# Mixer: output projection and residual add of the previous chunk moved earlier in the turn, with their semaphore waits regrouped

A Trainium2 kernel in raw Bass, reviewed for correctness before it was run.

## The reference

~~~python
import jax
import jax.numpy as jnp
from jax import lax
import numpy as np
D_MODEL = 1024
BATCH = 1
SEQ = 1024
DEPTH = 2
N_EVEN = (DEPTH + 1) // 2
N_ODD = DEPTH // 2
HEAD_DIM = 64
ATTN_HEADS = D_MODEL // (2 * HEAD_DIM)
ATTN_KV_HEADS = max(1, ATTN_HEADS // 4)
WINDOW = 128
ATTN_BLOCK = 128
SSM_D_INNER = D_MODEL // 2
SSM_HEAD_DIM = 64
SSM_HEADS = SSM_D_INNER // SSM_HEAD_DIM
SSM_GROUPS = 2
SSM_D_STATE = 128
SSM_CONV = 4
SSM_CHUNK = 128
SSM_CONV_CH = SSM_D_INNER + 2 * SSM_GROUPS * SSM_D_STATE
Q_COLS = ATTN_HEADS * HEAD_DIM
KV_COLS = ATTN_KV_HEADS * HEAD_DIM
MIX_WIDTH = Q_COLS + SSM_D_INNER
IN_COLS = Q_COLS + 2 * KV_COLS + SSM_D_INNER + SSM_CONV_CH + SSM_HEADS
CONV_CH = D_MODEL
CONV_KERNEL = 31
MOE_GROUPS = 4
MOE_EXPERTS_PER_GROUP = 8
MOE_EXPERTS = MOE_GROUPS * MOE_EXPERTS_PER_GROUP
MOE_TOP_K = 2
EXPERT_FF = D_MODEL // 2
MOE_BLOCK = 128
RMS_EPS = 1e-6
LN_EPS = 1e-5
kernel_name = 'hybrid_swa_ssd_conformer_hmoe'
def rms_norm(x, g):
    xf = x.astype(jnp.float32)
    y = xf * lax.rsqrt(jnp.mean(xf * xf, axis=-1, keepdims=True) + RMS_EPS)
    return (y * g.astype(jnp.float32)).astype(x.dtype)
def layer_norm(x, g, b):
    xf = x.astype(jnp.float32)
    mu = jnp.mean(xf, axis=-1, keepdims=True)
    var = jnp.mean(jnp.square(xf - mu), axis=-1, keepdims=True)
    y = (xf - mu) * lax.rsqrt(var + LN_EPS)
    return (y * g.astype(jnp.float32) + b.astype(jnp.float32)).astype(x.dtype)
def causal_depthwise_conv(x, w, b):
    k_width, ch = w.shape
    y = lax.conv_general_dilated(
        x, w[:, None, :].astype(x.dtype), window_strides=(1,), padding=[(k_width - 1, 0)],
        dimension_numbers=('NWC', 'WIO', 'NWC'), feature_group_count=ch)
    return y + b.astype(x.dtype)
def sliding_window_sink_attention(q, k, v, sinks):
    bsz, seq, n_heads, dh = q.shape
    n_kv = k.shape[2]
    rep = n_heads // n_kv
    blk = ATTN_BLOCK
    nb = seq // blk
    qb = q.reshape(bsz, nb, blk, n_kv, rep, dh)
    kb = k.reshape(bsz, nb, blk, n_kv, dh)
    vb = v.reshape(bsz, nb, blk, n_kv, dh)
    pad = ((0, 0), (1, 0), (0, 0), (0, 0), (0, 0))
    kk = jnp.concatenate([jnp.pad(kb, pad)[:, :-1], kb], axis=2)
    vv = jnp.concatenate([jnp.pad(vb, pad)[:, :-1], vb], axis=2)
    s = jnp.einsum('bnqkgd,bnskd->bnkgqs', qb, kk).astype(jnp.float32) * (dh ** -0.5)
    qi = jnp.arange(blk)[:, None]
    kj = jnp.arange(2 * blk)[None, :]
    rel = qi + blk - kj
    band = (rel >= 0) & (rel < WINDOW)
    real_key = (jnp.arange(nb)[:, None, None] > 0) | (kj >= blk)[None]
    mask = band[None] & real_key
    s = jnp.where(mask[None, :, None, None], s, -jnp.inf)
    sink = sinks.astype(jnp.float32).reshape(n_kv, rep)[None, None, :, :, None, None]
    m = jnp.maximum(jnp.max(s, axis=-1, keepdims=True), sink)
    p = jnp.exp(s - m)
    denom = jnp.sum(p, axis=-1, keepdims=True) + jnp.exp(sink - m)
    probs = (p / denom).astype(v.dtype)
    o = jnp.einsum('bnkgqs,bnskd->bnqkgd', probs, vv)
    return o.reshape(bsz, seq, n_heads * dh)
def ssd_chunked_scan(x, dt, a_coef, bm, cm):
    bsz, seq, n_heads, hp = x.shape
    n_groups, n_state = bm.shape[2], bm.shape[3]
    r = n_heads // n_groups
    lc = SSM_CHUNK
    nc = seq // lc
    xc = (x.astype(jnp.float32) * dt[..., None]).reshape(bsz, nc, lc, n_groups, r, hp)
    ac = (dt * a_coef).reshape(bsz, nc, lc, n_groups, r)
    bc = bm.astype(jnp.float32).reshape(bsz, nc, lc, n_groups, n_state)
    cc = cm.astype(jnp.float32).reshape(bsz, nc, lc, n_groups, n_state)
    a_cum = jnp.cumsum(ac, axis=2)
    seg = a_cum[:, :, :, None] - a_cum[:, :, None, :]
    tril = jnp.tril(jnp.ones((lc, lc), dtype=bool))[None, None, :, :, None, None]
    decay = jnp.exp(jnp.where(tril, seg, -jnp.inf))
    cb = jnp.einsum('bclgn,bcsgn->bclsg', cc, bc)
    y_diag = jnp.einsum('bclsgr,bcsgrp->bclgrp', cb[..., None] * decay, xc)
    decay_to_end = jnp.exp(a_cum[:, :, -1:] - a_cum)
    states = jnp.einsum('bclgn,bclgrp->bcgrpn', bc, decay_to_end[..., None] * xc)
    chunk_decay = jnp.exp(a_cum[:, :, -1])
    def step(h, inp):
        st, dec = inp
        return h * dec[..., None, None] + st, h
    h0 = jnp.zeros((bsz, n_groups, r, hp, n_state), jnp.float32)
    _, h_in = lax.scan(step, h0, (jnp.swapaxes(states, 0, 1), jnp.swapaxes(chunk_decay, 0, 1)))
    h_in = jnp.swapaxes(h_in, 0, 1)
    y_off = jnp.einsum('bclgn,bcgrpn->bclgrp', cc, h_in) * jnp.exp(a_cum)[..., None]
    return (y_diag + y_off).reshape(bsz, seq, n_heads, hp)
def mamba2_heads(z, xbc, dt, conv_w, conv_b, dt_bias, a_log, d_skip, out_norm_g):
    bsz, seq, _ = z.shape
    xbc = jax.nn.silu(causal_depthwise_conv(xbc, conv_w, conv_b))
    xs, bm, cm = jnp.split(xbc, [SSM_D_INNER, SSM_D_INNER + SSM_GROUPS * SSM_D_STATE], axis=-1)
    dt = jax.nn.softplus(dt.astype(jnp.float32) + dt_bias.astype(jnp.float32))
    a_coef = -jnp.exp(a_log.astype(jnp.float32))
    xh = xs.reshape(bsz, seq, SSM_HEADS, SSM_HEAD_DIM)
    y = ssd_chunked_scan(xh, dt, a_coef,
                         bm.reshape(bsz, seq, SSM_GROUPS, SSM_D_STATE),
                         cm.reshape(bsz, seq, SSM_GROUPS, SSM_D_STATE))
    y = y + d_skip.astype(jnp.float32)[:, None] * xh.astype(jnp.float32)
    y = y.reshape(bsz, seq, SSM_D_INNER) * jax.nn.silu(z.astype(jnp.float32))
    return rms_norm(y, out_norm_g).astype(z.dtype)
def attn_ssd_mixer(h, w_in, q_norm_g, k_norm_g, sinks, conv_w, conv_b, dt_bias, a_log, d_skip,
                   out_norm_g, w_out):
    bsz, seq, _ = h.shape
    proj = h @ w_in
    cuts = np.cumsum([Q_COLS, KV_COLS, KV_COLS, SSM_D_INNER, SSM_CONV_CH]).tolist()
    q, k, v, z, xbc, dt = jnp.split(proj, cuts, axis=-1)
    q = rms_norm(q.reshape(bsz, seq, ATTN_HEADS, HEAD_DIM), q_norm_g)
    k = rms_norm(k.reshape(bsz, seq, ATTN_KV_HEADS, HEAD_DIM), k_norm_g)
    v = v.reshape(bsz, seq, ATTN_KV_HEADS, HEAD_DIM)
    y_attn = sliding_window_sink_attention(q, k, v, sinks)
    y_ssm = mamba2_heads(z, xbc, dt, conv_w, conv_b, dt_bias, a_log, d_skip, out_norm_g)
    return jnp.concatenate([y_attn, y_ssm], axis=-1) @ w_out
def conformer_conv_module(h, w_pw1, b_pw1, w_dw, b_dw, ln_g, ln_b, w_pw2, b_pw2):
    u = h @ w_pw1 + b_pw1
    u = u[..., :CONV_CH] * jax.nn.sigmoid(u[..., CONV_CH:])
    u = causal_depthwise_conv(u, w_dw, b_dw)
    u = jax.nn.silu(layer_norm(u, ln_g, ln_b))
    return u @ w_pw2 + b_pw2
def hierarchical_moe(h, w_group, b_group, w_expert, b_expert, w_gate_up, w_down):
    bsz, seq, dm = h.shape
    n_tok = bsz * seq
    xt = h.reshape(n_tok, dm)
    g_logits = (xt @ w_group).astype(jnp.float32) + b_group.astype(jnp.float32)
    g_sel = jnp.argmax(g_logits, axis=-1)
    g_w = jnp.take_along_axis(jax.nn.softmax(g_logits, axis=-1), g_sel[:, None], axis=-1)[:, 0]
    e_all = (xt @ w_expert).astype(jnp.float32).reshape(n_tok, MOE_GROUPS, MOE_EXPERTS_PER_GROUP)
    e_all = e_all + b_expert.astype(jnp.float32)[None]
    e_logits = jnp.take_along_axis(e_all, g_sel[:, None, None], axis=1)[:, 0]
    top_v, top_i = lax.top_k(e_logits, MOE_TOP_K)
    gate = (g_w[:, None] * jax.nn.softmax(top_v, axis=-1)).reshape(-1)
    eid = (g_sel[:, None] * MOE_EXPERTS_PER_GROUP + top_i).reshape(-1)
    n_slots = n_tok * MOE_TOP_K
    tok = jnp.arange(n_slots) // MOE_TOP_K
    order = jnp.argsort(eid)
    eid_s, tok_s, gate_s = eid[order], tok[order], gate[order]
    counts = jnp.bincount(eid, length=MOE_EXPERTS)
    starts = jnp.cumsum(counts) - counts
    padded = (counts + MOE_BLOCK - 1) // MOE_BLOCK * MOE_BLOCK
    pends = jnp.cumsum(padded)
    pstarts = pends - padded
    row = pstarts[eid_s] + (jnp.arange(n_slots) - starts[eid_s])
    n_rows = n_slots + MOE_EXPERTS * MOE_BLOCK
    n_blocks = n_rows // MOE_BLOCK
    buf = jnp.zeros((n_rows, dm), h.dtype).at[row].set(xt[tok_s])
    block_expert = jnp.minimum(
        jnp.searchsorted(pends, jnp.arange(n_blocks) * MOE_BLOCK, side='right'), MOE_EXPERTS - 1)
    def expert_block(args):
        xb, e = args
        gu = xb @ w_gate_up[e]
        return (jax.nn.silu(gu[:, :EXPERT_FF]) * gu[:, EXPERT_FF:]) @ w_down[e]
    out = lax.map(expert_block, (buf.reshape(n_blocks, MOE_BLOCK, dm), block_expert))
    y_s = out.reshape(n_rows, dm)[row] * gate_s[:, None].astype(h.dtype)
    y = jnp.zeros((n_tok, dm), h.dtype).at[tok_s].add(y_s)
    return y.reshape(bsz, seq, dm)
def setup_inputs(seed: int = 0) -> dict:
    key = jax.random.key(seed)
    ks = iter(jax.random.split(key, 48))
    def nrm(shape, scale):
        return jax.random.normal(next(ks), shape, jnp.float32) * scale
    def gain(shape):
        return 1.0 + nrm(shape, 0.05)
    ne, no = N_EVEN, N_ODD
    u = jax.random.uniform(next(ks), (ne, SSM_HEADS), jnp.float32)
    dt0 = jnp.exp(u * (np.log(0.1) - np.log(0.001)) + np.log(0.001)).astype(jnp.float32)
    dt_bias = dt0 + jnp.log(-jnp.expm1(-dt0))
    a_log = jnp.log(jax.random.uniform(next(ks), (ne, SSM_HEADS), jnp.float32, 1.0, 16.0))
    return {
        'x': nrm((BATCH, SEQ, D_MODEL), 1.0),
        'mix_norm_g': gain((ne, D_MODEL)),
        'w_in': nrm((ne, D_MODEL, IN_COLS), D_MODEL ** -0.5),
        'q_norm_g': gain((ne, HEAD_DIM)),
        'k_norm_g': gain((ne, HEAD_DIM)),
        'attn_sinks': nrm((ne, ATTN_HEADS), 1.0),
        'ssm_conv_w': nrm((ne, SSM_CONV, SSM_CONV_CH), SSM_CONV ** -0.5),
        'ssm_conv_b': nrm((ne, SSM_CONV_CH), 0.02),
        'ssm_dt_bias': dt_bias,
        'ssm_a_log': a_log,
        'ssm_d': gain((ne, SSM_HEADS)),
        'ssm_out_norm_g': gain((ne, SSM_D_INNER)),
        'w_out': nrm((ne, MIX_WIDTH, D_MODEL), MIX_WIDTH ** -0.5),
        'conv_norm_g': gain((no, D_MODEL)),
        'conv_w_pw1': nrm((no, D_MODEL, 2 * CONV_CH), D_MODEL ** -0.5),
        'conv_b_pw1': nrm((no, 2 * CONV_CH), 0.02),
        'conv_w_dw': nrm((no, CONV_KERNEL, CONV_CH), CONV_KERNEL ** -0.5),
        'conv_b_dw': nrm((no, CONV_CH), 0.02),
        'conv_ln_g': gain((no, CONV_CH)),
        'conv_ln_b': nrm((no, CONV_CH), 0.02),
        'conv_w_pw2': nrm((no, CONV_CH, D_MODEL), CONV_CH ** -0.5),
        'conv_b_pw2': nrm((no, D_MODEL), 0.02),
        'moe_norm_g': gain((DEPTH, D_MODEL)),
        'moe_w_group': nrm((DEPTH, D_MODEL, MOE_GROUPS), D_MODEL ** -0.5),
        'moe_b_group': nrm((DEPTH, MOE_GROUPS), 0.01),
        'moe_w_expert': nrm((DEPTH, D_MODEL, MOE_EXPERTS), D_MODEL ** -0.5),
        'moe_b_expert': nrm((DEPTH, MOE_GROUPS, MOE_EXPERTS_PER_GROUP), 0.01),
        'moe_w_gate_up': nrm((DEPTH, MOE_EXPERTS, D_MODEL, 2 * EXPERT_FF), D_MODEL ** -0.5),
        'moe_w_down': nrm((DEPTH, MOE_EXPERTS, EXPERT_FF, D_MODEL), EXPERT_FF ** -0.5),
    }
def reference(x, mix_norm_g, w_in, q_norm_g, k_norm_g, attn_sinks, ssm_conv_w, ssm_conv_b,
              ssm_dt_bias, ssm_a_log, ssm_d, ssm_out_norm_g, w_out,
              conv_norm_g, conv_w_pw1, conv_b_pw1, conv_w_dw, conv_b_dw, conv_ln_g, conv_ln_b,
              conv_w_pw2, conv_b_pw2,
              moe_norm_g, moe_w_group, moe_b_group, moe_w_expert, moe_b_expert,
              moe_w_gate_up, moe_w_down):
    for layer in range(DEPTH):
        i = layer // 2
        if layer % 2 == 0:
            x = x + attn_ssd_mixer(rms_norm(x, mix_norm_g[i]), w_in[i], q_norm_g[i], k_norm_g[i],
                                   attn_sinks[i], ssm_conv_w[i], ssm_conv_b[i], ssm_dt_bias[i],
                                   ssm_a_log[i], ssm_d[i], ssm_out_norm_g[i], w_out[i])
        else:
            x = x + conformer_conv_module(rms_norm(x, conv_norm_g[i]), conv_w_pw1[i], conv_b_pw1[i],
                                          conv_w_dw[i], conv_b_dw[i], conv_ln_g[i], conv_ln_b[i],
                                          conv_w_pw2[i], conv_b_pw2[i])
        x = x + hierarchical_moe(rms_norm(x, moe_norm_g[layer]), moe_w_group[layer],
                                 moe_b_group[layer], moe_w_expert[layer], moe_b_expert[layer],
                                 moe_w_gate_up[layer], moe_w_down[layer])
    return x
_drawn_inputs = setup_inputs
def setup_inputs(seed=0):
    import zlib
    import numpy as np
    out = dict(_drawn_inputs(seed))
    spreads = {}
    factors = {'q_norm_g': 3.902,
     'k_norm_g': 2.784,
     'attn_sinks': 28.789,
     'conv_b_pw1': 2.983,
     'conv_ln_b': 4.027,
     'moe_b_group': 4.512,
     'moe_b_expert': 2.991,
     'conv_b_pw2': 2.735}
    for name, (base, spread) in spreads.items():
        noise = np.random.default_rng([zlib.crc32(name.encode()), seed]).standard_normal(out[name].shape)
        drawn = base * np.exp(spread * noise) if base else spread * noise
        out[name] = jnp.asarray(drawn.astype(out[name].dtype))
    for name, factor in factors.items():
        out[name] = (out[name] * factor).astype(out[name].dtype)
    return out
~~~

## The kernel before

This version passed the check below.

Parts that the change does not touch are left out, as marked.

~~~python
from contextlib import ExitStack
import numpy as np
import concourse.bass as bass
import concourse.mybir as mybir
from concourse.alu_op_type import AluOpType as ALU
F32 = mybir.dt.float32
I32 = mybir.dt.int32
BF16 = mybir.dt.bfloat16
ACT = mybir.ActivationFunctionType
AX = mybir.AxisListType
P = 128
D = 1024
T = 1024
NT = T // P
KD = D // P
DH = 64
NH = 8
NKV = 2
NS = 8
DI = 512
CONV_CH = 1024
SCONV = 4
KC = CONV_CH // P
Q0, K0, DT0, Z0, X0 = 0, 512, 768, 776, 1288
IN_COLS = 2312
TAPS = 31
HALO = TAPS - 1
NG, EG = 4, 8
NE = NG * EG
FF = 512
KF = FF // P
NR = NG + NE
NEG = -1.0e30
RMS_EPS = 1e-6
LN_EPS = 1e-5
MAX_OVER = NE
TB = 32
FIXED, FULL, LARGE = 2, 2, 14
# ... lines 39 to 44 left out
CAP = capacities()
class Link:
    def __init__(self, eng, sem, per=None):
        self.eng, self.sem, self.per, self.base, self.n = eng, sem, per, 0, 0
    def begin(self, turn):
        if self.per is not None and self.n:
            assert self.n == self.per, (self.n, self.per)
        self.base, self.n = turn * self.per, 0
# ... lines 53 to 58 left out
def wait(eng, sem, value):
    if not (isinstance(value, int) and value <= 0):
        eng.wait_ge(sem, value)
def semaphores(nc, ctx, suffix=""):
    made = []
    def clear():
        numbers = sorted(s.num for s in made)
        with nc.Block() as block:
            @block.gpsimd
            def _(pool):
                first = 0
                for n in range(1, len(numbers) + 1):
                    if n == len(numbers) or numbers[n] != numbers[n - 1] + 1:
                        pool.sem_clear(range(numbers[first], numbers[n - 1] + 1))
                        first = n
    ctx.callback(clear)
    def make(name):
        made.append(ctx.enter_context(nc.semaphore(name + suffix)))
        return made[-1]
    return make
class Trunk:
    def __init__(self, nc, ins, out):
        self.nc, self.i, self.out = nc, ins, out
    def build(self):
        nc = self.nc
        with ExitStack() as ctx:
            self.ctx = ctx
            sb = lambda name, shape, dt=F32: ctx.enter_context(nc.sbuf_tensor(name, shape, dt))
# ... lines 87 to 91 left out
            self.ps = ctx.enter_context(nc.psum_tensor("ps", [P, 8, 512], F32))
            self.w_router, self.b_router, self.g_moe = [], [], []
            self.router_loaded = ctx.enter_context(nc.semaphore("router_loaded"))
            self.token_slot = nc.dram_tensor("token_slot", (MAX_OVER * P, 1), I32).ap()
            self.hbuf = nc.dram_tensor("h_rows", (T, D), F32).ap()
            self.ybuf = nc.dram_tensor("y_rows", (2 * T, D), F32).ap()
            self.dma_sems = [{n: ctx.enter_context(nc.semaphore(f"{n}_{layer}")) for n in (
# ... lines 99 to 110 left out
def load_router(k, sp, n):
    I = k.i
    with k.nc.allow_non_contiguous_dma(reason="router weights and a gain by channel"):
        sp.dma_start(k.w_router[n][:, :, 0:NG], I["moe_w_group"][n].rearrange("(k p) n -> p k n", p=P)).then_inc(k.router_loaded, 16)
        sp.dma_start(k.w_router[n][:, :, NG:NR], I["moe_w_expert"][n].rearrange("(k p) n -> p k n", p=P)).then_inc(k.router_loaded, 16)
# ... lines 116 to 118 left out
def mixer(k):
    nc, x, ident, upper, ones, mhalf, ps = k.nc, k.x, k.ident, k.upper, k.ones, k.mhalf, k.ps
    I = k.i
    G_IN, CONV_B, CONV_W, G_SSM, G_QK, ROWS = 0, 1, 2, 6, 7, 8
    with ExitStack() as ctx:
        sb = lambda name, shape, dt=F32: ctx.enter_context(nc.sbuf_tensor(name, shape, dt))
# ... lines 125 to 191 left out
        pv_done, y_done, y_turned, o_done = sem("pv_done"), sem("y_done"), sem("y_turned"), sem("o_done")
        q_out, kv_out, z_out, x0_out, x1_out = sem("q_out"), sem("kv_out"), sem("z_out"), sem("x0_out"), sem("x1_out")
        qT_ready, xb_out, cb_out, s_out, rows_out, pT_ready = sem("qT_ready"), sem("xb_out"), sem("cb_out"), sem("s_out"), sem("rows_out"), sem("pT_ready")
        pv_out, y_out, yT_ready, x_added = sem("pv_out"), sem("y_out"), sem("yT_ready"), sem("x_added")
        qk_squared, qk_summed, qk_rstd, qk_normed = sem("qk_squared"), sem("qk_summed"), sem("qk_rstd"), sem("qk_normed")
        maxed, sinkm_ready, probs_ready, esink_ready = sem("maxed"), sem("sinkm_ready"), sem("probs_ready"), sem("esink_ready")
# ... lines 198 to 230 left out
        def _(pool):
# ... lines 232 to 285 left out
            rstd_of(1, NT)
            first = link.n
            def turn(c, p, nxt, nxt2, it):
                link.base, link.n = c * TURN_LINKS_POOL + first, 0
                pool.wait_ge(dec_ready, c + 1)
                pool.wait_ge(cb_out, c + 1)
# ... lines 292 to 312 left out
            TURN_LINKS_POOL = 4
            turns(pool, turn)
        @block.scalar
        def _(act):
# ... lines 317 to 332 left out
            def q_evacuate(c):
                act.wait_ge(q_projected, c + 1)
                if not (isinstance(c, int) and c == 0):
                    act.wait_ge(qk_turned, c)
                act.activation(q_raw[:], ps[:, PJ0, :], ACT.Copy).then_inc(q_out, 1)
                act.wait_ge(q_out, c + 1)
                if not (isinstance(c, int) and c < 2):
                    act.wait_ge(ycat_ready, c - 1)
                act.activation(sq_q, q_raw[:], ACT.Square).then_inc(qk_squared, 1)
            def kv_evacuate(c):
                act.wait_ge(kv_projected, c + 1)
                if not (isinstance(c, int) and c == 0):
                    act.wait_ge(v_ready, c)
                    act.wait_ge(dt_ready, c)
                act.activation(kvd[:], ps[:, PJ1, 0:264], ACT.Copy).then_inc(kv_out, 1)
                act.wait_ge(kv_out, c + 1)
                if not (isinstance(c, int) and c == 0):
                    act.wait_ge(qk_turned, c)
                act.activation(sq_k, kvd[:, 0:P], ACT.Square).then_inc(qk_squared, 1)
# ... lines 352 to 354 left out
            def x_evacuate(c, p, half):
                done, out = (x0_projected, x0_out) if half == 0 else (x1_projected, x1_out)
                bank = PJ1 if half == 0 else PJ0
                act.wait_ge(done, c + 1)
                if not (isinstance(c, int) and c == 0):
                    act.wait_ge(halo_ready, c)
                act.activation(cb[:, 4 * half:4 * half + 4, SCONV - 1:], ps[:, bank, :].rearrange("p (k t) -> p k t", k=4),
# ... lines 362 to 367 left out
            def silus(c, p):
                act.wait_ge(z_out, c + 1)
                if not (isinstance(c, int) and c == 0):
                    act.wait_ge(y2_ready, c)
                act.activation(zs[:], z[:], ACT.Silu).then_inc(zs_ready, 1)
                act.wait_ge(conv_done, 32 * (c + 1))
                if not (isinstance(c, int) and c == 0):
                    act.wait_ge(y_done, c)
                act.activation(sx[:, :, :], cv[:], ACT.Silu).then_inc(sx_ready, 1)
# ... lines 377 to 430 left out
        def _(dve):
# ... lines 432 to 441 left out
                dve.tensor_reduce(qk_ss[:, NH:NH + NKV], sq_k.rearrange("p (h d) -> p h d", d=DH), AX.X, ALU.add).then_inc(qk_summed, 1)
                dve.wait_ge(qk_rstd, c + 1)
                dve.tensor_tensor(qn[:].rearrange("p (h d) -> p h d", d=DH), q_raw[:].rearrange("p (h d) -> p h d", d=DH),
                                  qk_r[:, 0:8].unsqueeze(2).to_broadcast([P, NH, DH]), ALU.mult).then_inc(qk_normed, 1)
                for g in range(NKV):
                    ins = dve.tensor_scalar(kd[:, g, :, :], kvd[:, g * DH:(g + 1) * DH].unsqueeze(1).to_broadcast([P, 2, DH]),
                                            qk_r[:, 8 + g:9 + g], None, ALU.mult)
                ins.then_inc(qk_normed, 1)
            def convolve(c, p, half):
                dve.wait_ge(x0_out if half == 0 else x1_out, c + 1)
                tiles = range(4 * half, 4 * half + 4)
                for j in range(SCONV):
                    for t in tiles:
                        src, w = cb[:, t, j:j + P], par[:, t, CONV_W + j:CONV_W + j + 1]
                        if j == 0:
                            ins = dve.tensor_scalar(cv[:, t, :], src, w, par[:, t, CONV_B:CONV_B + 1], ALU.mult, ALU.add)
                        else:
                            ins = dve.scalar_tensor_tensor(out=cv[:, t, :], in0=src, scalar=w, in1=cv[:, t, :], op0=ALU.mult, op1=ALU.add)
                        ins.then_inc(conv_done, 1)
                    if j < SCONV - 1:
                        dve.wait_ge(conv_done, 32 * c + 16 * half + 4 * (j + 1))
            def halo(c, p):
                dve.wait_ge(conv_done, 32 * (c + 1))
                dve.tensor_copy(cb[:, :, 0:SCONV - 1], cb[:, :, P:P + SCONV - 1]).then_inc(halo_ready, 1)
            link = Link(dve, dve_link)
            dve.wait_ge(rows_turned, 1)
            turned = ps[:, S4, 0:KD * ROWS].rearrange("p (k n) -> p k n", k=KD)
            dve.tensor_copy(par[:, :, 0:G_QK], turned[:, :, 0:G_QK]).then_inc(par_ready, 1)
            dve.tensor_copy(par[:, 0:2, G_QK:ROWS], turned[:, 0:2, G_QK:ROWS]).then_inc(par_ready, 1)
            dve.wait_ge(rstd_ready, 1)
            normalise(0, 0)
            dve.wait_ge(par_ready, 2)
            hT_evacuate(0, 0)
            qk_norm(0)
            convolve(0, 0, 0)
            convolve(0, 0, 1)
            halo(0, 0)
            dve.wait_ge(x1_projected, 1)
            dve.wait_ge(rstd_ready, 2)
            normalise(1, 1)
            dve.wait_ge(small_loaded, 16 * 4)
            BEFORE, TURN = 0, 13
            def scores(c, p, g):
                dve.wait_ge(scored, 2 * c + g + 1)
                for b in range(2):
                    dve.tensor_tensor(s[:, g, 2 * b:2 * b + 2, :], ps[:, S4 + b, :].rearrange("p (j q) -> p j q", j=2),
                                      mask[:, p:p + 1, :].to_broadcast([P, 2, 2 * P]), ALU.add).then_inc(s_masked, 1)
                dve.wait_ge(s_masked, 4 * c + 2 * g + 2)
                dve.tensor_reduce(m[:, g, :], s[:, g, :, :], AX.X, ALU.max).then_inc(s_out, 1)
                dve.wait_ge(s_out, 2 * c + g + 1)
                link(dve.tensor_tensor(m[:, g, :].rearrange("p (b j) -> p b j", b=2), m[:, g, :].rearrange("p (b j) -> p b j", b=2),
                                       sinks[:, 4 * g:4 * g + 4].rearrange("p (j b) -> p b j", b=2), ALU.max))
                dve.tensor_tensor(sinkm[:, g, :].rearrange("p (b j) -> p b j", b=2), sinks[:, 4 * g:4 * g + 4].rearrange("p (j b) -> p b j", b=2),
                                  m[:, g, :].rearrange("p (b j) -> p b j", b=2), ALU.subtract).then_inc(sinkm_ready, 1)
                dve.tensor_scalar(nm[:, g, :], m[:, g, :], -1.0, None, ALU.mult).then_inc(maxed, 1)
            def yT_evacuate(c):
                dve.wait_ge(y_turned, c + 1)
                if not (isinstance(c, int) and c == 0):
                    dve.wait_ge(o_done, 2 * c)
                dve.tensor_copy(yT[:, 0:4, :], ps[:, TR, :].rearrange("p (k t) -> p k t", k=4)).then_inc(yT_ready, 1)
                dve.tensor_tensor(yT[:, 4:8, :], ps[:, TR + 1, :].rearrange("p (k t) -> p k t", k=4),
                                  par[:, 4:8, G_SSM:G_SSM + 1].to_broadcast([P, 4, P]), ALU.mult).then_inc(yT_ready, 1)
            def add_to_x(c):
                for half, bank in ((0, PJ1), (1, B7)):
                    dve.wait_ge(o_done, 2 * c + half + 1)
                    dve.tensor_tensor(x[:, at(c), 512 * half:512 * half + 512], ps[:, bank:bank + 1, :],
                                      x[:, at(c), 512 * half:512 * half + 512], ALU.add).then_inc(x_added, 1)
            def turn(c, p, nxt, nxt2, it):
                link.base, link.n = c * TURN + BEFORE, 0
                if nxt:
                    hT_evacuate(c + 1, 1 - p)
                dve.wait_ge(qk_turned, c + 1)
                dve.tensor_scalar(qT[:], ps[:, S4, :].rearrange("p (j q) -> p j q", j=4), par[:, 0, G_QK:G_QK + 1], DH ** -0.5, ALU.mult, ALU.mult).then_inc(qT_ready, 1)
                dve.tensor_scalar(kT[:, :, p, :], ps[:, S5, 0:256].rearrange("p (j q) -> p j q", j=2), par[:, 1, G_QK:G_QK + 1], None, ALU.mult).then_inc(qT_ready, 1)
                if not (isinstance(c, int) and c < 2):
                    add_to_x(c - 2)
                if not (isinstance(c, int) and c == 0):
                    yT_evacuate(c - 1)
                dve.wait_ge(cb_done, c + 1)
                link(dve.tensor_copy(acum[:], ps[:, B6, 256:264]))
                dve.tensor_tensor(cbm[:], ps[:, B6, 0:256].rearrange("p (g l) -> p g l", g=2),
                                  upper[:, :].unsqueeze(1).to_broadcast([P, 2, P]), ALU.mult).then_inc(cb_out, 1)
                dve.wait_ge(xb_turned, c + 1)
                dve.wait_ge(dt_ready, c + 1)
                xs = ps[:, TR, :].rearrange("p (h d) -> p h d", d=DH)
                link(dve.tensor_tensor(xskip[:].rearrange("p (h d) -> p h d", d=DH), xs, d_skip[:].unsqueeze(2).to_broadcast([P, NS, DH]), ALU.mult))
                dve.tensor_tensor(xdt[:], xs, dt[:, p, :].unsqueeze(2).to_broadcast([P, NS, DH]), ALU.mult).then_inc(xb_out, 1)
                if p == 0:
                    dve.wait_ge(mask_ready, it + 1)
                scores(c, p, 0)
                dve.wait_ge(rows_done, c + 1)
                for g, bank in ((0, B7), (1, B6)):
                    rows = ps[:, bank, :].rearrange("p (h l) -> p h l", h=4)
                    dve.tensor_copy(sm[:, 2, 4 * g:4 * g + 4].unsqueeze(2), rows[:, :, P - 1:P]).then_inc(dve_link, 1)
                    for h in range(4):
                        dve.tensor_scalar(seg[:, 4 * g + h, :], rows[:, h, :], acum[:, 4 * g + h:4 * g + h + 1], 0.0,
                                          ALU.subtract, ALU.min).then_inc(rows_out, 1)
                link.n += 2
                dve.wait_ge(dve_link, link.base + link.n)
                link(dve.tensor_copy(sm[:, 0, :], acum[:]))
                dve.tensor_tensor(sm[:, 1, :], sm[:, 2, :], acum[:], ALU.subtract).then_inc(seg_ready, 1)
                scores(c, p, 1)
                if nxt:
                    qk_norm(c + 1)
                    convolve(c + 1, 1 - p, 0)
                dve.wait_ge(pv_done, c + 1)
                dve.wait_ge(esink_ready, 2 * c + 2)
                dve.wait_ge(probs_ready, 8 * c + 8)
                link(dve.tensor_tensor(den[:], den[:], esink[:], ALU.add))
                link(dve.reciprocal(rden[:], den[:]))
                for g in range(2):
                    heads = lambda ap: ap.rearrange("p (j b d) -> p b j d", b=2, d=DH)
                    dve.tensor_tensor(heads(ycat[:, 256 * g:256 * g + 256]), heads(ps[:, S4, 256 * g:256 * g + 256]),
                                      rden[:, g, :].rearrange("p (b j) -> p b j", b=2).unsqueeze(3).to_broadcast([P, 2, 2, DH]),
                                      ALU.mult).then_inc(pv_out, 1)
                dve.wait_ge(y_done, c + 1)
                bc = lambda ap: ap.unsqueeze(2).to_broadcast([P, NS, DH])
                hd = lambda ap: ap.rearrange("p (h d) -> p h d", d=DH)
                link(dve.tensor_tensor(y[:], hd(ps[:, B6, :]), bc(se[:, 0, :]), ALU.mult))
                link(dve.tensor_tensor(state[:], state[:], bc(se[:, 2, :]), ALU.mult))
                link(dve.tensor_tensor(y[:], hd(ps[:, S5, :]), y[:], ALU.add))
                dve.tensor_tensor(state[:], hd(ps[:, B7, :]), state[:], ALU.add).then_inc(y_out, 1)
                link(dve.tensor_tensor(y[:], y[:], hd(xskip[:]), ALU.add))
                dve.wait_ge(zs_ready, c + 1)
                dve.tensor_tensor(y2[:], y[:].rearrange("p h d -> p (h d)"), zs[:], ALU.mult).then_inc(y2_ready, 1)
                dve.wait_ge(y_rstd, c + 1)
                dve.tensor_scalar(ycat[:, DI:D], y2[:], y_r[:], None, ALU.mult).then_inc(ycat_ready, 1)
                if nxt2:
                    dve.wait_ge(x1_projected, c + 2)
                    normalise(c + 2, p)
                if nxt:
                    convolve(c + 1, 1 - p, 1)
                    halo(c + 1, 1 - p)
                if nxt:
                    assert link.n == TURN, link.n
            turns(dve, turn)
            add_to_x(NT - 2)
            yT_evacuate(NT - 1)
            add_to_x(NT - 1)
        @block.tensor
        def _(pe):
            def turn_hn(c, p):
                pe.wait_ge(hn_ready, c + 1)
                for j in range(KD):
                    mm = pe.transpose(ps[:, TR + j // 4, (j % 4) * P:(j % 4 + 1) * P], hn[:, j * P:(j + 1) * P], ident[:])
                mm.then_inc(hn_turned, 1)
            def project(c, p, bank, n0, n1, done):
                for j in range(KD):
                    mm = pe.matmul(ps[:, bank, 0:n1 - n0], hT[:, j, :], w_in[:, j, n0:n1], start=(j == 0), stop=(j == KD - 1))
                mm.then_inc(done, 1)
            def project_x(c, p, half, bank, done):
                for t in range(4 * half, 4 * half + 4):
                    for j in range(KD):
                        mm = pe.matmul(ps[:, bank, (t % 4) * P:(t % 4 + 1) * P], w_in[:, j, X0 + t * P:X0 + (t + 1) * P], hT[:, j, :],
                                       start=(j == 0), stop=(j == KD - 1))
                mm.then_inc(done, 1)
            pe.wait_ge(ident_ready, 1)
            pe.wait_ge(rows_loaded, 16 * 9)
            for j in range(KD):
                n = ROWS if j < 2 else G_QK
                mm = pe.transpose(ps[:, S4, j * ROWS:j * ROWS + n], rows[0:n, j * P:(j + 1) * P], ident[0:n, 0:n])
            mm.then_inc(rows_turned, 1)
            turn_hn(0, 0)
            pe.wait_ge(hT_ready, 2)
            pe.wait_ge(wq_loaded, 16)
            project(0, 0, PJ0, Q0, K0, q_projected)
            pe.wait_ge(wkv_loaded, 32)
            project(0, 0, PJ1, K0, Z0, kv_projected)
            pe.wait_ge(wz_loaded, 16)
            pe.wait_ge(q_out, 1)
            project(0, 0, PJ0, Z0, X0, z_projected)
            pe.wait_ge(wx_loaded[0], 16)
            pe.wait_ge(kv_out, 1)
            project_x(0, 0, 0, PJ1, x0_projected)
            pe.wait_ge(wx_loaded[1], 16)
            pe.wait_ge(z_out, 1)
            project_x(0, 0, 1, PJ0, x1_projected)
            pe.wait_ge(consts, 14)
            pe.wait_ge(wo_loaded, 16)
            def scores(c, g):
                for h in range(4 * g, 4 * g + 4):
                    r = slice(DH * (h % 2), DH * (h % 2) + DH)
                    mm = pe.matmul(ps[:, S4 + h % 2, (h % 4 // 2) * 256:(h % 4 // 2) * 256 + 256], qT[r, h // 2, :],
                                   kT[r, g, :, :].rearrange("p s t -> p (s t)"), start=True, stop=True)
                mm.then_inc(scored, 1)
            def turn_probs(c, g):
                pe.wait_ge(probs_ready, 8 * c + 4 * g + 4)
                for slot in range(2):
                    for j in range(4):
                        mm = pe.transpose(ps[:, TR + slot, j * P:(j + 1) * P], s[:, g, j, slot * P:(slot + 1) * P], ident[:])
                mm.then_inc(probs_turned, 1)
            def turn_y(c):
                pe.wait_ge(ycat_ready, c + 1)
                pe.wait_ge(pv_out, 2 * c + 2)
                for j in range(KD):
                    mm = pe.transpose(ps[:, TR + j // 4, (j % 4) * P:(j % 4 + 1) * P], ycat[:, j * P:(j + 1) * P], ident[:])
                mm.then_inc(y_turned, 1)
            def project_out(c):
                pe.wait_ge(yT_ready, 2 * c + 2)
                for half, bank in ((0, PJ1), (1, B7)):
                    for j in range(KD):
                        mm = pe.matmul(ps[:, bank, :], yT[:, j, :], w_out[:, j, 512 * half:512 * half + 512], start=(j == 0), stop=(j == KD - 1))
                    mm.then_inc(o_done, 1)
            def turn(c, p, nxt, nxt2, it):
                first, second = isinstance(c, int) and c == 0, isinstance(c, int) and c < 2
                if nxt:
                    turn_hn(c + 1, 1 - p)
                pe.wait_ge(qk_normed, 2 * c + 2)
                for j in range(4):
                    pe.transpose(ps[:, S4, j * P:(j + 1) * P], qn[:, j * P:(j + 1) * P], ident[:])
                for g in range(NKV):
                    mm = pe.transpose(ps[:, S5, g * P:(g + 1) * P], kd[:, g, :, :].rearrange("p a d -> p (a d)"), ident[:])
                mm.then_inc(qk_turned, 1)
                if nxt:
                    pe.wait_ge(x1_out, c + 1)
                    pe.wait_ge(hT_ready, 2 * c + 4)
                    project(c + 1, 1 - p, PJ0, Q0, K0, q_projected)
                if not first:
                    turn_y(c - 1)
                pe.wait_ge(sx_ready, c + 1)
                pe.wait_ge(ua_ready, c + 1)
                for g in range(2):
                    pe.matmul(ps[:, B6, g * P:(g + 1) * P], sx[:, 4 + g, :], sx[:, 6 + g, :], start=True, stop=True)
                pe.matmul(ps[:, B6, 256:264], upper[:], a[:], start=True, stop=True).then_inc(cb_done, 1)
                pe.wait_ge(qT_ready, 2 * c + 2)
                scores(c, 0)
                if not first:
                    pe.wait_ge(yT_ready, 2 * c)
                for t in range(6):
                    mm = pe.transpose(ps[:, TR + t // 4, (t % 4) * P:(t % 4 + 1) * P], sx[:, t, :], ident[:])
                mm.then_inc(xb_turned, 1)
                if nxt:
                    pe.wait_ge(x0_out, c + 1)
                if not second:
                    pe.wait_ge(x_added, 2 * c - 2)
                if nxt:
                    project(c + 1, 1 - p, PJ1, K0, Z0, kv_projected)
                pe.wait_ge(cb_out, c + 1)
                pe.matmul(ps[:, B7, :], ones[:], ua[:, 0:4, :].rearrange("p h l -> p (h l)"), start=True, stop=True)
                pe.matmul(ps[:, B6, :], ones[:], ua[:, 4:8, :].rearrange("p h l -> p (h l)"), start=True, stop=True).then_inc(rows_done, 1)
                pe.wait_ge(s_out, 2 * c + 1)
                scores(c, 1)
                if nxt:
                    pe.wait_ge(q_out, c + 2)
                    project(c + 1, 1 - p, PJ0, Z0, X0, z_projected)
                pe.wait_ge(xb_out, 2 * c + 2)
                turn_probs(c, 0)
                if nxt:
                    pe.wait_ge(kv_out, c + 2)
                    project_x(c + 1, 1 - p, 0, PJ1, x0_projected)
                pe.wait_ge(pT_ready, 4 * c + 2)
                turn_probs(c, 1)
                pe.wait_ge(s_out, 2 * c + 2)
                pe.wait_ge(v_ready, c + 1)
                pe.wait_ge(pT_ready, 4 * c + 4)
                for h in range(NH):
                    g, j = h // 4, (h % 2) * 2 + h % 4 // 2
                    for slot in range(2):
                        mm = pe.matmul(ps[:, S4, h * DH:(h + 1) * DH], pT[:, g, slot, j, :], v[:, slot, g * DH:(g + 1) * DH],
                                       start=(slot == 0), stop=(slot == 1))
                mm.then_inc(pv_done, 1)
                pe.wait_ge(mt_ready, 2 * c + 2)
                for h in range(NS):
                    pe.matmul(ps[:, S5, h * DH:(h + 1) * DH], mt[:, h, :], xdt[:, h, :], start=True, stop=True)
                pe.wait_ge(rows_out, 8 * c + 8)
                for g in range(2):
                    pe.matmul(ps[:, B6, g * 256:(g + 1) * 256], sx[:, 6 + g, :], state[:, 4 * g:4 * g + 4, :].rearrange("p h d -> p (h d)"), start=True, stop=True)
                pe.wait_ge(xde_ready, c + 1)
                for g in range(2):
                    mm = pe.matmul(ps[:, B7, g * 256:(g + 1) * 256], btm[:, g * P:(g + 1) * P], xde[:, 4 * g:4 * g + 4, :].rearrange("p h d -> p (h d)"), start=True, stop=True)
                mm.then_inc(y_done, 1)
                if nxt:
                    pe.wait_ge(z_out, c + 2)
                    project_x(c + 1, 1 - p, 1, PJ0, x1_projected)
                    pe.wait_ge(x0_out, c + 2)
                if not first:
                    pe.wait_ge(y_out, c + 1)
                    project_out(c - 1)
            turns(pe, turn)
            turn_y(NT - 1)
            pe.wait_ge(x_added, 2 * NT - 2)
            project_out(NT - 1)
def moe(k, layer):
    nc, x, ident, upper, ones, mhalf, ps, I = k.nc, k.x, k.ident, k.upper, k.ones, k.mhalf, k.ps, k.i
    PAD = 1 << 16
    w_router, b_router, g_moe = k.w_router[layer], k.b_router[layer], k.g_moe[layer]
    blocks_of = [(q, tl) for q in range(NE) for tl in range(CAP[q] // TB)]
    first_of = [next(n for n, b in enumerate(blocks_of) if b[0] == q) for q in range(NE)]
    last_of = [first_of[q] + CAP[q] // TB - 1 for q in range(NE)]
    NB = len(blocks_of)
    NSORT = NE - FIXED
    with ExitStack() as ctx:
        sb = lambda name, shape, dt=F32: ctx.enter_context(nc.sbuf_tensor(f"{name}{layer}", shape, dt))
        sem = semaphores(nc, ctx, str(layer))
        wgu = sb("wgu", [P, 2, KD, 2 * FF])
        wd = sb("wd", [P, 2, KF, D])
        gates = sb("gates", [P, 2, NT])
        n_over = sb("n_over", [P, 1], I32)
        over_expert = sb("over_expert", [P, MAX_OVER], I32)
        order = sb("order", [P, NE], I32)
        hidx = sb("hidx", [P, NE], I32)
        yidx = sb("yidx", [P, P // TB, NE], I32)
        ss, rstd = sb("m_ss", [P, NT]), sb("m_rstd", [P, NT])
        h = sb("m_h", [P, 2, D])
        xT = sb("xT", [P, 2, KD, P])
        L = sb("logits", [P, NT, NR])
        strict = sb("strict", [P, P])
        desc = sb("desc", [P, NE])
        eid = sb("eid", [P, NE])
        pos_row = sb("pos_row", [P, P])
        select_rows = sb("select_rows", [P, P // TB, 4, TB])
        quarter = sb("quarter", [P, 1])
        iota_i = sb("iota_i", [P, P], I32)
        quarter_i = sb("quarter_i", [P, 1], I32)
        quarter_f = sb("quarter_f", [P, 4])
        slot_ids = sb("slot_ids", [P, 2, NT], I32)
        slot_next = sb("slot_next", [P, 2 * NT])
        pad = sb("pad", [P, MAX_OVER], I32)
        scan_mask = sb("scan_mask", [P, NE, NT + 1])
        gm, gw, wm = sb("gm", [P, NT]), sb("gw", [P, NT]), sb("wm", [P, NT])
        ge, go = sb("ge", [P, NT, NG]), sb("go", [P, NT, NG])
        E, W = sb("E", [P, NT, NE]), sb("W", [P, NT, NE])
        M = sb("M", [P, 2, NT, NE])
        M_flat = M[:, :, :, :].rearrange("p j i e -> p (j i) e")
        Msel = sb("Msel", [P, 2, NT, NE])
        Msel_flat = Msel[:, :, :, :].rearrange("p j i e -> p (j i) e")
        both = sb("both", [P, NE, NT + 1])
        top = [sb("top1_", [P, NT]), sb("top2_", [P, NT])]
        ex, den = sb("ex", [P, NT]), sb("m_den", [P, NT])
        pre = sb("pre", [P, NE, NT + 1])
        rank = sb("rank", [P, NE, NT])
        rank_sel, place_sel = sb("rank_sel", [P, 2 * NT]), sb("place_sel", [P, 2 * NT])
        key = sb("key", [P, NE])
        cmp = sb("cmp", [P, NE, NE])
        nth = sb("nth", [P, NSORT])
        up_to = sb("up_to", [P, NSORT])
        place = sb("place", [P, NE])
        V = sb("V", [P, 2 * NT, NE])
        R = sb("R", [P, 2 * NT, P])
        tab = sb("tab", [P, NE])
        empty, wrap, hf = sb("empty", [P, NE]), sb("wrap", [P, NE]), sb("hf", [P, NE])
        empty_y, yf = sb("empty_y", [P, P // TB, NE]), sb("yf", [P, P // TB, NE])
        order_f = sb("order_f", [P, NE])
        cap_e, excess = sb("cap_e", [P, NE]), sb("excess", [P, NE])
        extra, incl, shift, oe = sb("extra", [P, NE]), sb("incl", [P, NE]), sb("shift", [P, NE]), sb("oe", [P, MAX_OVER])
        one_row = sb("one_row", [P, NE])
        pos, posf = sb("pos", [P, 2 * NT], I32), sb("posf", [P, 2 * NT])
        xg = sb("xg", [P, 3, D])
        sg = sb("sg", [P, 2, P])
        hh = sb("hh", [P, 2, P])
        hhT = sb("hhT", [P, 2, P])
        y = sb("my", [P, 4, D // 4])
        over_y = R[:, 0:NT, :].rearrange("p n t -> p (n t)")
        over_hh = R[:, NT:NT + KF, :]
        over_sg = R[:, NT + KF:2 * NT, :].rearrange("p n t -> p (n t)")
# ... lines 797 to 823 left out
        LOGITS, TABLE, RANKS, TOTALS = 4, 5, 6, 7
        TRN, GU, HT, Y = 0, 2, 4, 6
        GATE, UP, DOWN = 2, 3, 4
# ... lines 827 to 996 left out
        def _(pe):
# ... lines 998 to 1070 left out
            for n in range(NB):
# ... lines 1072 to 1075 left out
                if n >= 2:
                    down(n - 2)
                if tl == 0 and q + 1 < NE:
                    turn_expert(q + 1)
            turn_hidden(NB - 1)
# ... lines 1081 to 1101 left out
        def _(dve):
# ... lines 1103 to 1118 left out
            G = L[:, :, 0:NG]
# ... lines 1120 to 1226 left out
            for n in range(NB):
# ... lines 1228 to 1233 left out
                tt(hh[:, n % 2, :], sg[:, n % 2, :], ps[:, GU + n % 2, P:2 * P], ALU.mult).then_inc(hh_ready, 1)
                if tl == 0 and q + 1 < NE:
                    dve.wait_ge(turned, q + 2)
                    xT_evacuate((q + 1) % 2, CAP[q + 1], xT_ready)
# ... lines 1238 to 1257 left out
def conformer(k):
    nc, x, ident, mhalf, ps, I = k.nc, k.x, k.ident, k.mhalf, k.ps, k.i
    PE_TAPS = 5
    DVE_TAPS = TAPS - PE_TAPS
    CT = D // P
    with ExitStack() as outer:
        osb = lambda name, shape, dt=F32: outer.enter_context(nc.sbuf_tensor(name, shape, dt))
# ... lines 1265 to 1269 left out
        with ExitStack() as ctx:
            sb = lambda name, shape, dt=F32: ctx.enter_context(nc.sbuf_tensor(name, shape, dt))
# ... lines 1272 to 1286 left out
            with ExitStack() as c1:
                ss, rstd = (c1.enter_context(nc.sbuf_tensor(n, [P, NT], F32)) for n in ("c_ss", "c_rstd"))
                h = c1.enter_context(nc.sbuf_tensor("c_h", [P, 2, D], F32))
                sq = c1.enter_context(nc.sbuf_tensor("c_sq", [P, D], F32))
                b_pw2 = c1.enter_context(nc.sbuf_tensor("b_pw2", [P, D], F32))
# ... lines 1292 to 1353 left out
            with ExitStack() as c2:
                sb2 = lambda name, shape: c2.enter_context(nc.sbuf_tensor(name, shape, F32))
# ... lines 1356 to 1366 left out
                DVE_STEPS = DVE_TAPS + 1
# ... lines 1368 to 1478 left out
        with ExitStack() as ctx:
            sb = lambda name, shape, dt=F32: ctx.enter_context(nc.sbuf_tensor(name, shape, dt))
# ... lines 1481 to 1489 left out
            staged, turned1, stats_ready, mv_ready, eps_ready, rs_ready, nb_ready = (sem(n) for n in (
                "staged", "turned1", "stats_ready", "mv_ready", "eps_ready", "rs_ready", "nb_ready"))
            un_ready, turned2, yT_ready, pw2_done, x_added = (sem(n) for n in ("un_ready", "turned2", "c_yT_ready", "pw2_done", "c_x_added"))
            block = ctx.enter_context(nc.Block())
            def turns(eng, turn):
# ... lines 1495 to 1500 left out
            def _(pool):
# ... lines 1502 to 1509 left out
                def turn(i, p, more):
                    if more:
                        pool.wait_ge(rs_ready, i + 1)
                        pool.sem_inc(waited, 1)
                        if not isinstance(i, int) or i + 2 < NT:
                            stage(i + 2, p)
                        root(i + 1)
                turns(pool, turn)
            @block.tensor
            def _(pe):
# ... lines 1520 to 1536 left out
                def turn(i, p, more):
# ... lines 1538 to 1540 left out
                    pe.wait_ge(yT_ready, i * CT + CT)
                    pe.wait_ge(x_added, i * 2 + 2)
                    project(i, p, 0)
                    if more:
# ... lines 1545 to 1567 left out
            def _(dve):
                dve.sem_inc(x_added, 4)
                def statistics(i):
                    dve.wait_ge(turned1, i + 1)
# ... lines 1572 to 1581 left out
                def turn(i, p, more):
                    if more:
                        statistics(i + 1)
                    for half in range(2):
                        dve.wait_ge(pw2_done, i * 2 + half + 1)
                        dve.tensor_tensor(x[:, at(i), 512 * half:512 * half + 512], ps[:, 4 + 2 * p + half:5 + 2 * p + half, :],
                                          x[:, at(i), 512 * half:512 * half + 512], ALU.add).then_inc(x_added, 1)
                turns(dve, turn)
INPUTS = ["x", "mix_norm_g", "w_in", "q_norm_g", "k_norm_g", "attn_sinks", "ssm_conv_w", "ssm_conv_b",
# ... lines 1591 to 1594 left out
def kernel(**inputs):
# ... lines 1596 to 1599 left out
    for name in INPUTS:
        a = np.ascontiguousarray(inputs[name])
        arrays[f"in_{name}"] = a
        aps[name] = nc.dram_tensor(f"in_{name}", a.shape, mybir.dt.from_np(a.dtype), kind="ExternalInput").ap()
    out = nc.dram_tensor("out", (1, T, D), F32, kind="ExternalOutput").ap()
# ... lines 1605 to 1608 left out
~~~

## The change

The output projection of chunk c-1 used to run at the end of turn c, and its residual add ran in turn c+1. The change issues `project_out(c - 1)` in the middle of turn c, right after the transposes of `sx`, and has the Vector engine run `add_to_x(c - 1)` after the first `scores` of the same turn. Banks PJ1 and B7 are then handed on inside one turn through `x_added`, and the tail after the loop gets shorter.

~~~diff
--- before.py
+++ after.py
@@ -512,10 +512,8 @@
                     hT_evacuate(c + 1, 1 - p)
                 dve.wait_ge(qk_turned, c + 1)
                 dve.tensor_scalar(qT[:], ps[:, S4, :].rearrange("p (j q) -> p j q", j=4), par[:, 0, G_QK:G_QK + 1], DH ** -0.5, ALU.mult, ALU.mult).then_inc(qT_ready, 1)
                 dve.tensor_scalar(kT[:, :, p, :], ps[:, S5, 0:256].rearrange("p (j q) -> p j q", j=2), par[:, 1, G_QK:G_QK + 1], None, ALU.mult).then_inc(qT_ready, 1)
-                if not (isinstance(c, int) and c < 2):
-                    add_to_x(c - 2)
                 if not (isinstance(c, int) and c == 0):
                     yT_evacuate(c - 1)
                 dve.wait_ge(cb_done, c + 1)
                 link(dve.tensor_copy(acum[:], ps[:, B6, 256:264]))
@@ -528,8 +526,10 @@
                 dve.tensor_tensor(xdt[:], xs, dt[:, p, :].unsqueeze(2).to_broadcast([P, NS, DH]), ALU.mult).then_inc(xb_out, 1)
                 if p == 0:
                     dve.wait_ge(mask_ready, it + 1)
                 scores(c, p, 0)
+                if not (isinstance(c, int) and c == 0):
+                    add_to_x(c - 1)
                 dve.wait_ge(rows_done, c + 1)
                 for g, bank in ((0, B7), (1, B6)):
                     rows = ps[:, bank, :].rearrange("p (h l) -> p h l", h=4)
                     dve.tensor_copy(sm[:, 2, 4 * g:4 * g + 4].unsqueeze(2), rows[:, :, P - 1:P]).then_inc(dve_link, 1)
@@ -574,9 +574,8 @@
                     halo(c + 1, 1 - p)
                 if nxt:
                     assert link.n == TURN, link.n
             turns(dve, turn)
-            add_to_x(NT - 2)
             yT_evacuate(NT - 1)
             add_to_x(NT - 1)
         @block.tensor
         def _(pe):
@@ -669,15 +668,21 @@
                     pe.wait_ge(yT_ready, 2 * c)
                 for t in range(6):
                     mm = pe.transpose(ps[:, TR + t // 4, (t % 4) * P:(t % 4 + 1) * P], sx[:, t, :], ident[:])
                 mm.then_inc(xb_turned, 1)
-                if nxt:
+                if not first:
                     pe.wait_ge(x0_out, c + 1)
-                if not second:
-                    pe.wait_ge(x_added, 2 * c - 2)
+                    pe.wait_ge(y_out, c)
+                    project_out(c - 1)
+                if nxt:
+                    pe.wait_ge(x0_out, c + 1)
+                if not first:
+                    pe.wait_ge(x_added, 2 * c - 1)
                 if nxt:
                     project(c + 1, 1 - p, PJ1, K0, Z0, kv_projected)
                 pe.wait_ge(cb_out, c + 1)
+                if not first:
+                    pe.wait_ge(x_added, 2 * c)
                 pe.matmul(ps[:, B7, :], ones[:], ua[:, 0:4, :].rearrange("p h l -> p (h l)"), start=True, stop=True)
                 pe.matmul(ps[:, B6, :], ones[:], ua[:, 4:8, :].rearrange("p h l -> p (h l)"), start=True, stop=True).then_inc(rows_done, 1)
                 pe.wait_ge(s_out, 2 * c + 1)
                 scores(c, 1)
@@ -712,15 +717,10 @@
                 mm.then_inc(y_done, 1)
                 if nxt:
                     pe.wait_ge(z_out, c + 2)
                     project_x(c + 1, 1 - p, 1, PJ0, x1_projected)
-                    pe.wait_ge(x0_out, c + 2)
-                if not first:
-                    pe.wait_ge(y_out, c + 1)
-                    project_out(c - 1)
             turns(pe, turn)
             turn_y(NT - 1)
-            pe.wait_ge(x_added, 2 * NT - 2)
             project_out(NT - 1)
 def moe(k, layer):
     nc, x, ident, upper, ones, mhalf, ps, I = k.nc, k.x, k.ident, k.upper, k.ones, k.mhalf, k.ps, k.i
     PAD = 1 << 16
~~~

## The check

The check is the build for the chip, then a run in the instruction-level simulator with its race detector on. The run must end, and the outputs must be finite and agree with the reference within bounds. The ways it can end:

A. it passes
B. a data race: two accesses to the same memory (SBUF, PSUM or DRAM) that nothing orders, a PSUM bank conflict among them
C. a semaphore race: a wait that different increments can meet, or an increment or clear that is not ordered with a wait and can change what the wait sees
D. deadlock or hang: instructions wait on each other for ever, whether the build finds the cycle, the simulator stops, or the run times out
E. NaN or inf turns up in an output or on the way
F. wrong values: finite, but they differ from the reference by more than the check allows
G. a read of memory that was never written or still holds another tile's data, or an access out of bounds
H. the build refuses the kernel: no space, an operand or instruction that the hardware rules do not allow, or a check of the builder such as low-precision accumulation
I. the chip stops the program with an error

## The review, before the run

**PJ1 through turn c (safe).** `x_evacuate(c, p, 0)` reads it, and the PE waits `x0_out, c + 1` before `project_out(c - 1)` writes it. The Vector engine reads it after `o_done` 2c-1. The kv projection of c+1 waits `x_added, 2 * c - 1`, which is the first half of that add. In turn 7 there is no kv projection, but the wait remains.

**B7 (safe).** The state product of turn c-1 is read before `y_out` reaches c, and the PE waits `y_out, c`. The second half of the add brings `x_added` to 2c, and the PE waits for that before the `rows_done` matmuls. After the loop, `yT_ready` 16 follows the last `y_out` in Vector program order, and `x_added` 14 was already met in turn 7. Dropping the `2 * NT - 2` wait is therefore harmless.

**Counts (safe).** `add_to_x` runs for 0..6 in turns 1..7 and for 7 in the tail, so `x_added` ends at 16. `o_done` also ends at 16. `yT_evacuate(c - 1)` waits `o_done` 2(c-1), which `project_out(c - 2)` reached in turn c-1.

**Deadlock (none found).** Before it waits for `x_added`, the PE has issued scores(c, 0), the `sx` transposes and the output projection. From the PE, the Vector engine needs only those and work that the PE issued before them to get through `scores(c, p, 0)` and `add_to_x(c - 1)`. It waits for `rows_done` only afterwards.

**x, yT, TR, B6 (safe).** Tile c-1 of x was normalised earlier on the same engine, and the Vector engine has since waited for `hn_turned`, which the PE raises after its wait for `hn_ready`. TR is still guarded by `yT_ready, 2 * c`. The next write to B6 follows `sx_ready`, hence `conv_done`, which follows the Vector reads of B6. Values and arithmetic order are unchanged.

**What the removed wait also guarded.** The old turn ended with `pe.wait_ge(y_out, c + 1)`. That wait covered more than B7. It also ordered the next turn's first writes to S4 and S5, the `qn` and `kd` transposes, after the Vector reads of `ps[:, S4, ...]` (attention output, `pv_out`) and `ps[:, S5, :]` (the diagonal SSM term). The new wait `pe.wait_ge(y_out, c)` comes after those transposes.

For turns 1 to 6 another path remains. `turn_hn(c + 1)` waits `hn_ready, c + 2`, and `normalise(c + 1)` runs late in Vector turn c-1, after both reads. Turn 1 already relied on this, because turn 0 never waited for `y_out`.

Turn 7 has `nxt` false, so `turn_hn` is skipped. Its first wait is `pe.wait_ge(qk_normed, 2 * c + 2)`, that is 16. `qk_norm(7)` runs in Vector turn 6 before `dve.wait_ge(pv_done, c + 1)`, so 16 says nothing about the reads of S4 and S5 that follow.

At the end of turn 6 the PE issues the S4 and S5 products, signals `y_done` 7, waits `z_out` 8 and runs `project_x(7, ...)` into PJ0. Then it transposes into S4 and S5. The waits that would imply the reads are finished, `ycat_ready` 7 and `pv_out` 14 in `turn_y(6)`, come after the transposes. `y_out` 7 comes later still.

So the Vector reads of turn 6 and the PE writes of turn 7 on S4 and S5 have no order. The x projection makes an actual overlap unlikely in time, but elapsed time is not an ordering. The Trainium skill's page "PSUM — Partial Sum Buffer" asks for a semaphore between TensorE writes and VectorE reads of one bank and quadrant.

The one way out lies in lines not shown. If ACT evacuates z of chunk 7 only after waiting for `y2_ready` 7, then `z_out` 8 would carry the order. PE order argues against it: z is projected before x0, and the Vector engine needs `x0_out` before it reaches the attention output, so z is most likely evacuated early.

The place that deserves least trust is the start of PE turn 7, the transposes into S4 and S5.

Chances: A 0.14, B 0.78, C 0.02, D 0.03, E 0.00, F 0.02, G 0.01, H 0.00, I 0.00.

Forecast: B.

## The result

The version failed with a data race.

~~~text
PsumBankConflict: PSUM bank conflict (core 0): PE WRITE(ps) and the earlier DVE READ(ps) both use PSUM bank 4, partitions 0-31, and nothing orders them: the earlier instruction is DVE instruction #617 and engine PE is only synchronized with DVE instructions through #597. Two engines may not access one 2048-byte PSUM bank within the same 32-partition quadrant at the same time, reads included and whether or not their bytes overlap (here partitions 0-127 on DVE and 0-127 on PE): the bank is one single-ported RAM per partition and the hardware does not arbitrate. On trn2 the NEFF runs to completion and NRT reports TRAINIUM_NC_ERROR_TYPE_PSUM_COLLISION (NRT_EXEC_COMPLETED_WITH_ERR, code 1004), a colliding read can return corrupted data and a colliding Activation or DVE write is mostly dropped; measured for every pairing of a PE write, an Activation read or write and a DVE read or write in one block, clean across quadrants and across banks. Order the two with a semaphore wait, or put them on different banks. (neuron-cc's scheduler fences such pairs, in a pass concourse does not run; Tile serializes the accesses to each PSUM bank.)
Prior Instruction I-1624 : DVE TensorTensor out=[dt.float32@ycat_set+256:[[1024, 128], [64, 2], [128, 2], [1, 64]]] in=[dt.float32@ps_set+2304:[[4096, 128], [64, 2], [128, 2], [1, 64]], dt.float32@rden_set+4:[[8, 128], [1, 4], [0, 64]]] op=AluOpType.mult  update:S[pv_out]++1
Current Instruction I-3001 :  PE Matmult wait:S[qk_normed]>=16 out=[dt.float32@ps_set+2048:[[4096, 128], [1, 128]]] in=[dt.float32@ident_set:[[128, 128], [1, 128]], dt.float32@q_raw_set:[[512, 128], [1, 128]]] start_tensor_calc=True stop_tensor_calc=True is_transpose=True tile_size=(128, 128) tile_position=(0, 0) 
~~~

## The repair

A later version passed the same check. Against the failing version:

~~~diff
--- before.py
+++ after.py
@@ -639,18 +639,21 @@
                 pe.wait_ge(yT_ready, 2 * c + 2)
                 for half, bank in ((0, PJ1), (1, B7)):
                     for j in range(KD):
                         mm = pe.matmul(ps[:, bank, :], yT[:, j, :], w_out[:, j, 512 * half:512 * half + 512], start=(j == 0), stop=(j == KD - 1))
                     mm.then_inc(o_done, 1)
             def turn(c, p, nxt, nxt2, it):
                 first, second = isinstance(c, int) and c == 0, isinstance(c, int) and c < 2
                 if nxt:
                     turn_hn(c + 1, 1 - p)
+                if not first:
+                    pe.wait_ge(pv_out, 2 * c)
+                    pe.wait_ge(y_out, c)
                 pe.wait_ge(qk_normed, 2 * c + 2)
                 for j in range(4):
                     pe.transpose(ps[:, S4, j * P:(j + 1) * P], qn[:, j * P:(j + 1) * P], ident[:])
                 for g in range(NKV):
                     mm = pe.transpose(ps[:, S5, g * P:(g + 1) * P], kd[:, g, :, :].rearrange("p a d -> p (a d)"), ident[:])
                 mm.then_inc(qk_turned, 1)
                 if nxt:
                     pe.wait_ge(x1_out, c + 1)
                     pe.wait_ge(hT_ready, 2 * c + 4)
~~~

## Why

**The fault.** Two PE waits decide the case. The old turn ended, for every chunk but the first, with `pe.wait_ge(y_out, c + 1)` before `project_out(c - 1)`. The change moved the projection up and waits `pe.wait_ge(y_out, c)` there, after the transposes that open the turn.

The lost wait did two jobs. It freed B7 for the projection, which the new wait still does. It also kept the next turn's transposes into S4 and S5 behind the Vector reads of those banks.

**The trip.** The PE instruction waits `S[qk_normed]>=16`. The code waits `2 * c + 2`, so c = 7. Its output starts at element 2048, which is 4 banks of 512: bank 4, the first transpose into `ps[:, S4, ...]`.

The Vector instruction reads 2304 = 2048 + 256, takes `rden` at 4 and increments `pv_out`. It is the g = 1 multiply of the attention output.

**The arithmetic.** `qk_norm(7)` runs in Vector turn 6. Its last `kd` scaling brings `qk_normed` to 16.

After it come 16 instructions of `convolve(7, ..., 0)` (4 taps by 4 tiles), the `den` addition, the reciprocal and the two multiplies: 20 instructions, counting compute instructions only. 597 + 20 = 617, exactly the message. So PE knows of the Vector engine up to the `kd` scaling and no further.

**Why turn 7.** In turns 1 to 6 `turn_hn(c + 1)` first waits `hn_ready, c + 2`. `normalise(c + 1)` runs late in Vector turn c-1, after the reads; the increment inside it is in lines left out. In turn 7 `nxt` is false, so that path is gone. `pv_out` 14 and `ycat_ready` 7 are waited in `turn_y(6)`, after the transposes.

`z_out` 8 might have carried the order. The message shows that it did not, since PE had already passed that wait.

**The repair.** It adds, before the transposes, `pe.wait_ge(pv_out, 2 * c)` and `pe.wait_ge(y_out, c)`. For c = 7 these are 14 and 7: two `pv_out` increments and one `y_out` increment in each of turns 0 to 6. The first covers the S4 reads. The second covers the S5 read too, because the `state` addition that increments `y_out` follows it in Vector order.

This is a cure: the waits are met only after the Vector reads of the banks about to be written. They add no cycle: up to its `y_out` increment, Vector turn 6 waits in the code shown for nothing later from PE than `y_done` 7, and the repaired version ran to its end.

`y_out` alone probably suffices. The version before the change passed with `y_out` 7 and without `pv_out` 14 ahead of these transposes. Its `x0_out` 8 wait cannot have carried the order, because the Vector engine itself waits for `x0_out` 8 before the attention multiplies. A repair with `y_out` only is not run.

The repair leaves the moved `project_out` and `add_to_x` and the `x_added` waits as they were and passed, so their new places are not at fault in themselves; the fault is the ordering lost with the old wait.

**Not settled.** The message names only bank 4. By the code the S5 read of turn 6 was equally unordered, but no message shows it. The cost of the added waits is not shown.

## On a chip

It could do harm: the Trainium skill's page "PSUM — Partial Sum Buffer" says the hardware does not arbitrate a TensorE write against a VectorE read of one bank and quadrant, raises `PSUM_COLLISION`, and lets the read return wrong data. Whether the two would overlap here is not shown: after `y_done` the PE still runs the 32 matmuls of `project_x` into PJ0 before the transposes, which makes an overlap on S4 unlikely but orders nothing.

## The review in hindsight

The review was right in letter, turn and first instruction, and of the two banks it named the message confirms S4. The deciding step was to ask what else the removed wait ordered: "That wait covered more than B7." It then looked for a substitute path, found `hn_ready`, and saw that it vanishes where `nxt` is false: "Turn 7 has `nxt` false, so `turn_hn` is skipped."

Taking `qk_normed` 16 back to its increment in `qk_norm(7)`, ahead of `dve.wait_ge(pv_done, c + 1)`, gave the same ordering that the tool reports as #597 against #617.

One path stayed open, through `z_out` 8. The review called an early z evacuation "most likely" from PE order. That was a likelihood and not a proof, since the evacuation of z is in lines left out. It was stated as the way out and priced in the chances, so there is no real flaw. The message closed it.

## What to carry to other kernels

When a wait is moved or weakened, list every later access of that engine that it ordered, not only the one it stood next to, and name for each the wait that now does the job.
Trace the last trip separately: a wait under a condition such as `nxt` can carry an ordering through all trips but that one.
Before a PE write into a reused PSUM bank, look, for each engine that read the bank, for a wait on an increment attached to its last read or to a later compute instruction of that engine; a wait on an earlier increment alone proves nothing about the read.
